# A change to a kernel

A Trainium2 kernel in Tile. Each change is traced through the code before it is run; then its result is given, and at the end why.

## The inputs

From the reference program:

~~~python
D_MODEL = 1024
BATCH = 1
SEQ = 512
DEPTH = 2
CTX_LEN = 256
GRID_W = 64
N_BRANCH = 3
NA_HEADS = 8
NA_DH = 64
NA_KH = 8
NA_KW = 16
MLA_HEADS = 8
MLA_NOPE = 64
MLA_ROPE = 32
MLA_V = 64
MLA_Q_RANK = 384
MLA_KV_RANK = 256
MLA_QBLOCK = 128
LRU_W = 512
LRU_BLOCKS = 8
LRU_BS = LRU_W // LRU_BLOCKS
LRU_C = 8.0
CONV_W = 4
D_FF = 4 * D_MODEL
ROPE_BASE = 10000.0
EPS = 1e-6
NEG = -1e30
NA_WIDTH = NA_HEADS * NA_DH
MLA_WIDTH = MLA_HEADS * MLA_V
MLA_QK = MLA_NOPE + MLA_ROPE
SPLITS = (NA_WIDTH, NA_WIDTH, NA_WIDTH, MLA_Q_RANK, MLA_KV_RANK, MLA_ROPE, LRU_W, LRU_W, N_BRANCH * D_MODEL)
IN_COLS = sum(SPLITS)
kernel_name = "hybrid_na_mla_rglru_prefix_block"
~~~

The reference program's inputs, by name, type and shape:

~~~text
x: float32 [1, 512, 1024]
c: float32 [1, 1024]
ctx: float32 [1, 256, 1024]
c_ctx: float32 [1024]
w_mod: float32 [2, 1024, 6144]
b_mod: float32 [2, 6144]
g_mix: float32 [2, 1024]
g_mlp: float32 [2, 1024]
w_in: float32 [2, 1024, 6304]
na_q_gain: float32 [2, 64]
na_k_gain: float32 [2, 64]
na_rpb: float32 [2, 8, 15, 31]
mla_qa_gain: float32 [2, 384]
w_q_b: float32 [2, 384, 768]
mla_kva_gain: float32 [2, 256]
w_kv_b: float32 [2, 256, 1024]
mla_q_gain: float32 [2, 96]
mla_k_gain: float32 [2, 96]
lru_conv_w: float32 [2, 4, 512]
lru_conv_b: float32 [2, 512]
lru_wa: float32 [2, 2, 8, 64, 64]
lru_ba: float32 [2, 2, 512]
lru_wx: float32 [2, 2, 8, 64, 64]
lru_bx: float32 [2, 2, 512]
lru_lambda: float32 [2, 2, 512]
w_na_o: float32 [2, 512, 1024]
w_mla_o: float32 [2, 512, 1024]
w_lru_o: float32 [2, 512, 1024]
w_o: float32 [2, 1024, 1024]
w_ff1: float32 [2, 1024, 4096]
w_ff2: float32 [2, 4096, 1024]
~~~

## The kernel

This version passes the check below. Parts that the changes do not touch are left out, as marked.

~~~python
import math
from contextlib import ExitStack
import numpy as np
import concourse.bacc as _bacc
import concourse.bass as bass
import concourse.tile as tile
from concourse import mybir
from concourse._compat import with_exitstack
from concourse.bass_utils import run_bass_kernel_spmd
F32 = mybir.dt.float32
F32R = mybir.dt.float32r
BF16 = mybir.dt.bfloat16
# ... lines 13 to 17 left out
LAT = 512
CTX = 256
TOK = LAT + CTX
# ... lines 21 to 23 left out
KT = 8
# ... lines 25 to 93 left out
        for half in range(2):
# ... lines 95 to 105 left out
def _offsets(depth):
    off, at = {}, 0
    for k in _all_keys(depth):
# ... lines 109 to 116 left out
    at = 0
# ... lines 118 to 122 left out
def kernel_body(ctx: ExitStack, tc: tile.TileContext, A: dict, order: list, record: bool, tap=None):
    nc = tc.nc
    ctx.enter_context(tc.manual_schedule())
    depth = A["vec"].shape[0]
    woff, _ = _offsets(depth)
    act, dve, pool, pe = nc.scalar, nc.vector, nc.gpsimd, nc.tensor
    if tap is None:
# ... lines 130 to 147 left out
    SCE = "DPPPPPPP"
# ... lines 149 to 152 left out
    S0 = 3
    TL0 = 6, 12, 5, "DPDPDPDP"
    TL1 = 8, 8, 2, "DDDPDDDP"
    TL4 = 4, 8, 4, "DPDPDPDP"
    TL5 = 8, 10, 2, "DDDDDDDD"
    TL2 = 8, 12, 5, "DPDPDPDP"
    TL3 = 12, 6, 3, "DDDDDDDD"
    SQ0 = None
# ... lines 161 to 169 stand in the diff
    FFR = 1
    LDR = 1
    WOM = ('PD', 'alt')
    FFM = ('PD', 'alt')
    mark = getattr(tap, "mark", lambda *a: None)
    cst = ctx.enter_context(tc.tile_pool(name="cst", bufs=1))
    sml = ctx.enter_context(tc.tile_pool(name="sml", bufs=2))
    wp = ctx.enter_context(tc.tile_pool(name="wp", bufs=1))
    tp = ctx.enter_context(tc.tile_pool(name="tp", bufs=1))
    psp = ctx.enter_context(tc.tile_pool(name="psp", bufs=1, space=bass.MemoryType.PSUM))
    drp = ctx.enter_context(tc.tile_pool(name="drp", bufs=1, space=bass.MemoryType.DRAM))
    cnt = [0]
    def nm(s):
        cnt[0] += 1
        return f"{s}_{cnt[0]}"
    def pg(name, dt=F32):
        return tp.tile([128, TOK], dt, tag="t", bufs=NPG, name=nm(name))
    def ld(name):
        return tp.tile([128, TOK], F32, tag="ld", bufs=4, name=nm(name))
    def dps(name):
        return psp.tile([128, 1024], F32, tag="D", bufs=2, name=nm(name))
    def aps(name):
        return psp.tile([128, 512], F32, tag="A", bufs=4, name=nm(name))
    def small(name, shape, dt=F32, bufs=2):
        return sml.tile(shape, dt, tag=name, bufs=bufs, name=nm(name))
    class Stream:
        def __init__(self):
            self.nraw = self.nsp = self.nget = 0
            self.mode = "PD"
            self.raw, self.hl, self.low, self.defer = {}, {}, None, True
        def load(self, j):
            while self.nraw <= j and self.nraw < len(order):
# ... lines 202 to 205 left out
                t = wp.tile([128, 1024], F32, tag="wr", bufs=NRAW, name=nm("wr"))[:, :a * b]
                nc.sync.dma_start(t, A["wst"][woff[k]:woff[k] + 128 * a * b].rearrange("(p n) -> p n", p=128))
                self.raw[self.nraw] = t
                self.nraw += 1
        def split(self, j):
            while self.nsp <= j and self.nsp < len(order):
                if order[self.nsp] == BAR:
                    return
                self.load(self.nsp)
                t = self.raw.pop(self.nsp)
                a, b = _page_shape(order[self.nsp])
                hi = wp.tile([128, 1024], F32R, tag="wh", bufs=8, name=nm("wh"))[:, :a * b]
                lo = wp.tile([128, 1024], F32R, tag="wh", bufs=8, name=nm("wl"))[:, :a * b]
                mode = self.mode if self.mode != "alt" else ALT[self.nsp % 2]
                if mode[0] == "A":
                    act.activation(hi, t, AF.Copy)
                else:
                    pool.tensor_scalar(hi, t, 1.0, 0.0, op0=ALU.mult, op1=ALU.add)
                self.flush()
                self.low = (dve if mode[1] == "D" else pool, lo, t, hi)
                if not self.defer:
                    self.flush()
                self.hl[self.nsp] = (hi.rearrange("p (a b) -> p a b", a=a), lo.rearrange("p (a b) -> p a b", a=a))
                self.nsp += 1
        def flush(self):
            if self.low is not None:
                eng, lo, t, hi = self.low
                eng.tensor_tensor(out=lo, in0=t, in1=hi, op=ALU.subtract)
                self.low = None
        def get(self, key):
            if record:
                order.append(key)
            assert order[self.nget] == key, (order[self.nget], key)
            self.split(self.nget)
            if self.nsp == self.nget + 1:
                self.flush()
            self.nget += 1
            return self.hl.pop(self.nget - 1)
        def bar(self):
            self.flush()
            if record:
                order.append(BAR)
            assert order[self.nget] == BAR and self.nsp == self.nraw == self.nget
            self.nget = self.nsp = self.nraw = self.nget + 1
        def ahead(self):
            if not record:
                self.split(self.nget + LOOK)
                self.load(self.nget + LOOK + 1)
    W = Stream()
    class Background:
        def __init__(self):
            self.q = []
            self.rate = 1.0
            self.credit = 0.0
        def add(self, g, front=False):
            self.q.insert(0, g) if front else self.q.append(g)
            return g
        def step(self):
            self.credit += self.rate
            while self.credit >= 1:
                self.credit -= 1
                while self.q:
                    if next(self.q[0], self) is self:
                        self.q.pop(0)
                    else:
                        break
        def finish(self, g):
            while g in self.q:
                for _ in self.q[0]:
                    pass
                self.q.pop(0)
            for _ in g:
                pass
    bg = Background()
    ident = cst.tile([128, 128], F32, name="ident")
    ones_f = cst.tile([128, 128], F32, name="ones_f")
    dve.memset(ones_f, 1.0)
    junk = cst.tile([128, TOK], BF16, name="junk")
    junk_a = cst.tile([128, 96], BF16, name="junk_a")
    vec = [cst.tile([128, NV], F32, name=f"vec{i}") for i in range(depth)]
    rep = [cst.tile([128, 64], F32, name=f"rep{i}") for i in range(depth)]
    mods = [cst.tile([128, 2, 48], F32, name=f"mods{i}") for i in range(depth)]
    cT = cst.tile([128, 8, 2], F32, name="cT")
# ... lines 289 to 295 stand in the diff
        for s in streams:
            ps = dps("sB")
            for j in range(KT):
                pe.matmul(ps[:, 128 * j:128 * j + 128], sT[:, j, s:s + 1].to_broadcast([128, 128]), ident, start=True, stop=True)
            act.activation(sB[s], ps[:, :768], AF.Copy)
            act.activation(sB[2][:, 256 * s:256 * s + 256], ps[:, 768:], AF.Copy)
    wscp = []
    def load_sc(n):
        for _ in range(n):
# ... lines 305 to 307 left out
            nc.sync.dma_start(t[:, :c], A["wsc"][:, 768 * j:768 * j + c])
            wscp.append(t)
    nc.sync.dma_start(cT, A["cT"])
    nc.sync.dma_start(ident, A["ident"])
    nc.sync.dma_start(vec[0], A["vec"][0])
    x = []
    for k in range(KT):
        t = pg("x")
        nc.sync.dma_start(t, A["x"][k])
        x.append(t)
    del t
# ... lines 319 to 322 left out
    def mod_group(i, g, streams):
        acc = small("macc", [128, 2, 3, 2])
        tail = ld("mod")
        nc.sync.dma_start(tail, A["wmod"][i, g, 3])
        cur = ld("mod")
        nc.sync.dma_start(cur, A["wmod"][i, g, 0])
        yield
        for j in range(3):
            t = cur
            if j < 2:
                cur = ld("mod")
                nc.sync.dma_start(cur, A["wmod"][i, g, j + 1])
# ... lines 335 to 341 left out
        for s in streams:
            m = mods[i][:, s, 3 * g:3 * g + 3]
# ... lines 344 to 346 left out
    def mods_gen(i):
        for g in range(5 if i == 0 else 0, 16):
            yield from mod_group(i, g, (0, 1) if i < depth - 1 or g < 6 else (0,))
    mbg, cbg = Background(), Background()
    def split_sb(src, hi, lo):
        act.activation(hi, src, AF.Copy)
        dve.tensor_tensor(out=lo, in0=src, in1=hi, op=ALU.subtract)
    def split_ps(ps, hi, lo, scale=None, late=None):
# ... lines 355 to 372 left out
        for _ in range(3):
# ... lines 374 to 378 left out
        for _ in rsqrt_steps(y, ss, n, mul):
# ... lines 380 to 384 left out
    def mm_T(ps, wh, wl, hi, lo, sg, kts, at=None):
# ... lines 386 to 400 left out
    def T_tile(key, hi, lo, sg, name):
        wh, wl = W.get(key)
        ps = dps(name)
        mm_T(ps, wh, wl, hi, lo, sg, KT, at=0)
        return ps
    class Norm:
# ... lines 407 to 411 left out
        def stat(self, k, g, eng=None):
# ... lines 413 to 444 left out
            ps = dps("R") if n > 512 else aps("R")
# ... lines 446 to 448 left out
        def gain(self, k0=0, k1=8):
# ... lines 450 to 455 left out
        def range(self, g):
            return self.groups[g][0][1], self.groups[g][-1][2]
        def scale_x(self, k, g, eng=dve):
            a, b = self.range(g)
            t = pg("xn")
            eng.tensor_tensor(out=t[:, :b - a], in0=self.xs[k][:, a:b], in1=self.R[g][:, :b - a], op=ALU.mult)
            return t
        def shift(self, k, g, t):
            i = self.i
            a, b = self.range(g)
            for s, c, d_ in self.groups[g]:
                pool.tensor_scalar(t[:, c - a:d_ - a], t[:, c - a:d_ - a], self.G[s][:, k:k + 1],
                                   mods[i][:, s, self.shcol + k:self.shcol + k + 1], op0=ALU.mult, op1=ALU.add)
            if self.H[k] is None:
                self.H[k], self.L[k] = pg("h", F32R), pg("l", F32R)
        def split(self, k, g, t):
            a, b = self.range(g)
            split_sb(t[:, :b - a], self.H[k][:, a:b], self.L[k][:, a:b])
        def finish(self, g, wait, gap, engines):
            self.rstd(g)
            for _ in range(wait):
                yield
            self.spread(g)
            yield
            if not self.G:
                self.gain()
            prev = None
            for k in range(KT):
                t = self.scale_x(k, g, pool if engines[k] == "P" else dve)
                self.shift(k, g, t)
                for _ in range(gap):
                    yield
                if prev is not None:
                    self.split(k - 1, g, prev)
                prev = t
            self.split(KT - 1, g, prev)
            yield
    def proj_tok(keys_, hi, lo, toks, N):
        ds_ = []
        for _ in range(2):
            d = dps("pt")
            ds_ += [d[:, 0:512], d[:, 512:1024]]
        ds_ += [aps("pt") for _ in range(toks - 4)]
        kk = 0
        total = sum(_page_shape(k)[0] for k in keys_)
        for key in keys_:
            wh, wl = W.get(key)
            nk = _page_shape(key)[0]
            for k in range(nk):
                for t in range(toks):
                    c = slice(128 * t, 128 * t + 128)
                    o = ds_[t][:, :N]
                    pe.matmul(o, hi[kk][:, c], wh[:, k, :], start=kk == 0, stop=False)
                    pe.matmul(o, hi[kk][:, c], wl[:, k, :], start=False, stop=False)
                    pe.matmul(o, lo[kk][:, c], wh[:, k, :], start=False, stop=kk == total - 1)
                kk += 1
                if k == 0:
                    W.ahead()
                else:
                    W.flush()
# ... lines 516 to 526 stand in the diff
                    j0 = j - 1 if q == 6 else j
                    runs = need.setdefault((p, side), [])
                    if runs and j0 - runs[-1][1] < 8:
                        runs[-1][1] = j
                    else:
                        runs.append([j0, j])
            self.runs = sorted((a, b, ps) for ps, rs in need.items() for a, b in rs)
        def load(self):
            while self.runs and len(self.raw) < NRAW:
                _, last_, (p, side) = self.runs.pop(0)
                k = self.keys[p][side]
                t = wp.tile([128, 1024], F32, tag="wr", bufs=NRAW, name=nm("wr"))
                nc.sync.dma_start(t, A["wst"][woff[k]:woff[k] + 131072].rearrange("(p n) -> p n", p=128))
                self.raw[p, side] = (t, last_)
        def half(self, p, side, h):
            return self.raw[p, side][0][:, 512 * h:512 * h + 512]
        def sums(self, j):
# ... lines 544 to 553 stand in the diff
            if q in (6, 3):
                src = self.f.pop((p, name))
            else:
# ... lines 557 to 574 stand in the diff
        act.activation(t[:, :n], src, AF.Copy)
        eng.tensor_tensor(out=t[:, n:2 * n], in0=src, in1=t[:, :n], op=ALU.subtract)
    def block_tail(nr, g, O, hf, n, w0, wait, gap, engines):
        for _ in range(w0):
            yield
        nr.sum(g)
        nr.rstd(g)
        for _ in range(wait):
            yield
        nr.spread(g)
        yield
# ... lines 586 to 610 stand in the diff
            (pool if engines[k] == "P" else dve).tensor_tensor(out=t, in0=nr.xs[k][:, a:b], in1=nr.R[g][:, :n], op=ALU.mult)
            for s, c, d_ in nr.groups[g]:
                pool.tensor_scalar(t[:, c - a:d_ - a], t[:, c - a:d_ - a], nr.G[s][:, k:k + 1],
# ... lines 614 to 624 stand in the diff
        nr.sum(g)
        yield from nr.finish(g, wait, gap, engines)
    bias_col, bias_w = _bias_layout()
    class Softmax:
        def __init__(self, S, sg, P, bias):
            self.S, self.sg, self.P, self.bias = S, sg, P, bias
            self.l2, self.nmx = small("l2", [128, 2], bufs=6), small("nmx", [128, 1], bufs=6)
        def maxima(self):
            if self.bias is not None:
                (c0, w0), (c1, w1) = self.sg
                m2 = small("m2", [128, 2], bufs=6)
                dve.tensor_tensor_reduce(out=self.P[:, :w0], in0=self.S[:, c0:c0 + w0], in1=self.bias, scale=1.0, scalar=-3.0e38,
                                         op0=ALU.add, op1=ALU.max, accum_out=m2[:, 0:1])
                dve.reduce_max(m2[:, 1:2], self.S[:, c1:c1 + w1], axis=AX)
                dve.tensor_scalar(self.nmx, m2[:, 0:1], m2[:, 1:2], -1.0, op0=ALU.max, op1=ALU.mult)
            else:
                (c0, w), = self.sg
                dve.reduce_max(self.nmx, self.S[:, c0:c0 + w], axis=AX, negate=True)
        def exp(self):
            if self.bias is not None:
                (c0, w0), (c1, w1) = self.sg
                act.activation(self.P[:, :w0], self.P[:, :w0], AF.Exp, bias=self.nmx, accum_out=self.l2[:, 0:1])
                act.activation(self.P[:, w0:w0 + w1], self.S[:, c1:c1 + w1], AF.Exp, bias=self.nmx, accum_out=self.l2[:, 1:2])
            else:
                (c0, w), = self.sg
                act.activation(self.P[:, :w], self.S[:, c0:c0 + w], AF.Exp, bias=self.nmx, accum_out=self.l2[:, 0:1])
        def scale(self):
            w = sum(n for _, n in self.sg)
            if self.bias is not None:
# ... lines 654 to 657 left out
    def attn_groups(kind, h, need_ctx):
        out = []
        for pair in ((0, 1), (2, 3)):
            if kind == "na":
# ... lines 662 to 664 left out
                out.append((h, pair, win, com + [4, 5] + ext, True))
            else:
                out.append((h, pair, [[0, 1, 2, 3]] * 2, [0, 1, 2, 3, 4, 5], False))
        if need_ctx:
            out.append((h, (4, 5), [[], []], [4, 5], False))
        return out
    def v_evac(Vs, t, ps):
        b = 4 * t
        while b < 4 * t + 4:
            e = min(4 * t + 4, (b // 6 + 1) * 6)
            dst = Vs[b // 6][:, 128 * (b % 6):128 * (b % 6) + 128 * (e - b)].rearrange("p (r q d) -> p r q d", q=4, d=64)
            src = ps[:, 64 * (b - 4 * t):64 * (e - 4 * t)].rearrange("p (r q d) -> p r q d", q=2, d=64)
            if e == 4 * t + 4 and b == 4 * t:
                split_ps(src, dst[:, :, 0:4:3, :], dst[:, :, 1:3, :])
# ... lines 679 to 685 left out
    class Pipe:
# ... lines 687 to 704 left out
        def pop(self, take=True, sm=None):
            if sm is None:
                self.scale()
            u = self.pend.pop(0) if take and self.pend else None
            if u is not None:
                for _ in self.t_step(u):
                    pass
            if sm is not None:
                sm.exp()
                self.soft = sm
            self.flush()
            if u is not None:
                while self.vq:
                    self.v_step(self.vq.pop(0))
                if u[1] == 1:
                    self.vq.append(u[0])
# ... lines 721 to 733 left out
        def flush(self):
            for f in self.late:
                f()
            self.late = []
        def s_step(self, u):
# ... lines 739 to 744 left out
            S = dps("S")
# ... lines 746 to 756 left out
            P = pg("P")
# ... lines 758 to 764 left out
        def t_step(self, u):
            st, e = u
            h, pair, win, union, biased = st["g"]
            P = st.pop(("P", e))
# ... lines 769 to 774 left out
            for p_ in range(len(st["hi"])):
                js = [(j - 3 * p_, c) for j, c in mine if j // 3 == p_]
                if not js:
                    continue
                T = aps("T")
# ... lines 780 to 782 left out
                src = T[:, :128 * m].rearrange("p (k q) -> p k q", q=128)
# ... lines 784 to 830 left out
        ps = aps("scp")
# ... lines 832 to 856 left out
        for c, ps in pec.pop(k):
# ... lines 858 to 860 left out
        for (wh, wl), ps in zip(fw, pss):
# ... lines 862 to 866 left out
    def scale_k(k):
        eng = pool if SCE[k] == "P" else dve
        eng.tensor_tensor(out=x[k], in0=x[k], in1=nrm.R[0], op=ALU.mult)
# ... lines 870 to 880 left out
    W.mode = WM0
# ... lines 882 to 912 left out
    W.mode = "PD"
# ... lines 914 to 937 left out
    for i in range(depth):
        last = i == depth - 1
        vc = vec[i]
        nq = LAT if last else TOK
        qt = nq // 128
        sgq, sga = segs(nq), segs(TOK)
# ... lines 944 to 988 left out
        u, uh, ul, gl, hs = [None] * 4, [None] * 4, [None] * 4, [None] * 4, [None] * 4
# ... lines 990 to 1019 left out
        def lru_gen(fp):
# ... lines 1021 to 1024 left out
            r_, g_, s_ = {}, {}, {}
# ... lines 1026 to 1114 left out
        W.defer = DF[0]
        bg.rate = 0.5 if i == 0 else 1
        mbg.rate = MR0 if i == 0 else 0
        if i == 0:
            mgen = mbg.add(mods_gen(0))
# ... lines 1120 to 1128 left out
        bg.rate = 0.5
# ... lines 1130 to 1134 left out
        bg.rate = 0.8 if last else 0.6
# ... lines 1136 to 1145 left out
        mbg.rate = MR1 if i == 0 else 0
# ... lines 1147 to 1197 left out
        def na_prep(pr):
            qk = na["qk", pr // 2]
            res = []
            for nme, toks in (("q", qt), ("k", 6)):
                a, b = pg(nme + "Th", F32R), pg(nme + "Tl", F32R)
                for c0, c1 in segs(128 * toks):
                    T = aps("qkT")
# ... lines 1205 to 1267 left out
        W.defer = DF[2]
        mbg.rate = MR4 if i == 0 else 0
        gate_align()
        W.mode = "PP"
        bg.rate = 1
# ... lines 1273 to 1326 left out
        def m_T(dst, view, kts, toks, gcol):
            for k in range(kts):
                T = dps("mT")
# ... lines 1330 to 1336 left out
        bg.rate = 4.0 / gq
        cbg.rate = 16 // gq
# ... lines 1339 to 1342 left out
        cbg.rate = 1
# ... lines 1344 to 1348 left out
        def mla_proj(half):
# ... lines 1350 to 1383 left out
            def chain():
                eng = pool if half else dve
# ... lines 1386 to 1423 left out
        def mla_prep(h):
            res = ml["T", h] = [0, 96]
            for nme, toks in (("q", qt), ("k", 6)):
                pgs = ml[nme, h // 4]
                a, b = pg(nme + "Th", F32R), pg(nme + "Tl", F32R)
                for c0, c1 in segs(128 * toks):
                    T = aps("qkT")
# ... lines 1431 to 1438 left out
        bg.rate = 1
        gate_tile()
        chs.append(mla_proj(1))
        mqT = mkT = None
        bg.add(mla_prep(0))
        while gdone[0] < 24 * gq:
            gate_tile()
        bg.finish(bg.add(iter(())))
        hi = lo = None
        def branch_src(b):
            oh, ol = [], []
            for f in range(4):
                if b < 2:
                    t = pg("or")
                    nc.sync.dma_start(t[:, :nq], o_d[i][4 - 4 * b + f][:, :nq])
# ... lines 1454 to 1456 left out
                split_sb(t[:, :nq], a[:, :nq], c[:, :nq])
                oh.append(a)
                ol.append(c)
                if f % 2:
                    yield
            src[b] = (oh, ol)
        src = {}
# ... lines 1464 to 1466 left out
        def mla_o(h):
            if o_mla[h // 2] is None:
                o_mla[h // 2] = pg("o_mla")
            return o_mla[h // 2]
        def mla_fill():
            bg.step()
            mbg.step()
        pipe = Pipe(LA, lambda h: ml["T", h], lambda h: ml["V", h // 4], None, mla_o, mla_fill)
        mbg.rate = MR2
        mbg.add(chs[1])
        for h in range(8):
            if h == 3:
                mbg.finish(chs[1])
            if h == 7:
                bg.add(s0)
            pg_ = bg.add(mla_prep(h + 1), front=True) if h < 7 else None
            pipe.feed(attn_groups("mla", h, not last))
            if pg_ is not None:
                bg.finish(pg_)
            ml.pop(("T", h))
            if h == 3:
                del ml["q", 0], ml["k", 0]
# ... lines 1489 to 1494 stand in the diff
        th = {}
        steps = [(b, g0, m) for b, g0 in ((0, 0), (1, 16), (2, 8)) for m in range(8)]
# ... lines 1497 to 1503 stand in the diff
            b, g0, m = steps[s]
            th_load(s)
            th_load(s + 1)
            if m % 2 == 0:
                wcur[0] = W.get(("br", i, b, m // 2))
            wh, wl = wcur[0]
            m2 = m % 2
            ps = dps("br")
            mm_T(ps, wh[:, 4 * m2:4 * m2 + 4], wl[:, 4 * m2:4 * m2 + 4], src[b][0], src[b][1], sgq, 4,
                 at=0 if m2 == 0 else None)
            t = th.pop(s)
            if b == 0:
                y[m] = pg("y")
                dve.scalar_tensor_tensor(out=y[m][:, :nq], in0=t[:, :nq], scalar=1.0, in1=ps[:, :nq],
                                         op0=ALU.add, op1=ALU.mult)
                return
            dve.scalar_tensor_tensor(out=t[:, :nq], in0=t[:, :nq], scalar=1.0, in1=ps[:, :nq], op0=ALU.add, op1=ALU.mult)
            if b == 1:
                pool.tensor_tensor(out=y[m][:, :nq], in0=y[m][:, :nq], in1=t[:, :nq], op=ALU.add)
            else:
                (pool if YE[m] == "P" else dve).tensor_tensor(out=y[m][:, :nq], in0=y[m][:, :nq], in1=t[:, :nq], op=ALU.add)
                yh[m], yl[m] = pg("yh", F32R), pg("yl", F32R)
                split_sb(y[m][:, :nq], yh[m][:, :nq], yl[m][:, :nq])
                y[m] = None
        bg.rate = 1
        bg.finish(s0)
# ... lines 1530 to 1532 left out
        bg.finish(dg)
# ... lines 1534 to 1539 left out
        while 1 not in src:
            bg.step()
        bg.add(s1, front=True)
        for s in range(8, 16):
# ... lines 1544 to 1546 left out
            nc.sync.dma_start(t[:, :nq], A["x"][k][:, :nq] if i == 0 else x_d[k])
            x.append(t)
        bg.finish(s1)
        for s in range(16, 24):
            branch_tile(s)
        o_mla = src = None
        mark(f"L{i} wo")
        W.defer = DF[4]
        g1h = small("g1h", [128, 2, 8])
        for s in range(1 if last else 2):
            dve.tensor_scalar(g1h[:, s, :], mods[i][:, s, 16:24], 0.5, None, op0=ALU.mult)
        grp = (((0, 0, 256),), ((0, 256, 512),)) if last else even
# ... lines 1559 to 1574 stand in the diff
            seq.append((BLEAD[i] - 1, 2))
            for p in pairs:
                for q in (6, 5, 7, 3, 4) if p < BLEAD[i] else (1, 3, 6, 5, 7, 2, 4):
                    if q != 3:
                        seq.append((p, q))
                    elif prev is not None:
                        seq.append((prev, 3))
                prev = p
            seq.append((prev, 3))
        nf = None
        for g, parts in enumerate(grp):
            a, b = parts[0][1], parts[-1][2]
            W.mode = WOM[g]
            bg.rate = WOR
            for m in range(8):
                ps = T_tile(("o", i, m), yh, yl, ((a, b),), "wo")
                for s, p0, p1 in parts:
# ... lines 1592 to 1597 stand in the diff
                        BW.load()
                    else:
                        W.bar()
                        BW.ahead(1)
            if g == 0:
                nf = bg.add(block_tail(nrm2, 0, O[0], hf, n, *TB0) if BLK[i] else norm_tail(nrm2, 0, *(TL0, TL4)[i]), front=True)
        bg.finish(nf)
        yh = yl = None
        tap(f"x1{i}", x, None)
        W.mode = "PD"
        mark(f"L{i} mlp")
        if BLK[i]:
            nf = bg.add(block_tail(nrm2, 1, O[0], hf, n, *TB1), front=True)
# ... lines 1611 to 1638 stand in the diff
                ld_ = lead(p)
                h0, h1 = slice(0, n), slice(n, 2 * n)
                if q == 1:
                    X = st["X"] = pg("bx")
                    act.activation(X[:, h1] if ld_ else X[:, h0], st["b"][:, :n], AF.Copy)
                elif q == 2 and ld_:
                    act.activation(st["X"][:, h0], st.pop("b")[:, :n], AF.Relu)
                    square(j, st["X"][:, h0], False)
                elif q == 2:
                    add(st["X"][:, h0], st.pop("a"), st["X"][:, h0])
                    square(j, st["X"][:, h0])
                elif q == 6:
                    Y = st["Y"] = pg("by")
                    if ld_:
                        add(Y[:, h0], st["b"], st["X"][:, h1])
                    else:
                        act.activation(Y[:, h0], st["b"][:, :n], AF.Copy)
                elif q == 7:
                    Y = st["Y"]
                    if ld_:
                        add(Y[:, h1], st["b"], st["X"][:, h1])
                    else:
                        act.activation(Y[:, h1], st["b"][:, :n], AF.Copy)
                    add(Y[:, h1], st["c"], Y[:, h1])
                    square(j, Y[:, h1])
                elif q == 4 and ld_:
                    add(st["X"][:, h1], st.pop("b"), st["X"][:, h1])
                    square(j, st["X"][:, h1])
                elif q == 4:
                    act.activation(st["X"][:, h1], st.pop("b")[:, :n], AF.Relu)
                    square(j, st["X"][:, h1], False)
                elif q == 3:
# ... lines 1671 to 1772 stand in the diff
                fresh = bank not in st
                if fresh:
                    st[bank] = dps("fc") if bank == "c" else aps("f" + bank)
                ps = st[bank][:, :n]
                for k in range(4):
                    for i_, (w0, b0) in enumerate(((0, 0), (0, n), (512, 0))):
                        pe.matmul(ps, wt[:, w0 + 128 * k:w0 + 128 * k + 128], B[k][:, b0:b0 + n],
# ... lines 1780 to 1799 stand in the diff
            for g, parts in enumerate(two):
                a, b = parts[0][1], parts[-1][2]
                W.mode = FFM[g]
                bg.rate = FFR
                for m in range(8):
                    ps = T_tile(("ff2", i, 3, m), uh, ul, ((a, b),), "f2")
                    for s, p0, p1 in parts:
                        dve.scalar_tensor_tensor(out=x[m][:, p0:p1], in0=ps[:, p0 - a:p1 - a], scalar=mods[i][:, s, 40 + m:41 + m],
                                                 in1=x[m][:, p0:p1], op0=ALU.mult, op1=ALU.add)
                    if g == 0:
                        pool.dma_start(x_d[m], x[m][:, :LAT])
# ... lines 1811 to 1813 left out
            bg.finish(nf)
            pend_fin = bg.add(norm_tail(nxt, 1, *TL3), front=True)
            uh = ul = None
            W.mode = "PD"
# ... lines 1818 to 1820 left out
        W.defer = DF[5]
# ... lines 1822 to 1824 left out
        bg.rate = LDR
        nxt = None if last else Norm(i + 1, x, V_GMIX, 8, 0, two)
        for c in range(4):
            uh, ul, ut = [None] * 8, [None] * 8, [None] * 8
            def ff1(m, sg):
                ps = T_tile(("ff1", i, 8 * c + m), h2, l2_, sg, "f1")
                a, b = sg[0][0], sg[-1][1]
                if uh[m] is None:
                    uh[m], ul[m] = pg("uh", F32R), pg("ul", F32R)
# ... lines 1834 to 1837 left out
                split_sb(t[:, a:b], uh[m][:, a:b], ul[m][:, a:b])
            m0 = 0
            if c == 0:
                for m in range(LEAD):
                    ff1(m, (nrm2.range(0),))
                bg.finish(nf)
                bg.rate = 0.5
                for m in range(LEAD):
                    ff1(m, (nrm2.range(1),))
                m0 = LEAD
                if not last:
                    spread_c()
                    mgen = mbg.add(mods_gen(i + 1))
                    mbg.rate = 0.3
            for m in range(m0, 8):
                ff1(m, sgq)
# ... lines 1854 to 1857 left out
                    ps = T_tile(("ff2", i, c, m), uh, ul, sgq, "f2")
# ... lines 1859 to 1871 left out
                    ps = T_tile(("ff2", i, c, m), uh, ul, ((a, b),), "f2")
# ... lines 1873 to 1882 left out
        W.mode = "PD"
        tap(f"x2{i}", x, None)
        nrm = nxt
def _host(a):
    f = np.float32
    depth = a["w_in"].shape[0]
# ... lines 1889 to 1984 left out
~~~

## The check

Each version is built for the chip and then run in the instruction-level simulator with its race detector on. The run must end, and the outputs must be finite and agree with the reference within bounds. A version can fail by a data race, a semaphore race, a deadlock, NaN or inf, wrong values, a read of memory that it has not written, or a refusal by the build. The simulator fills memory that was never written with NaN and refuses most reads of bytes that still belong to an earlier tile. Tile gives a tile its slot at its first write; tiles of one tag take their slots in the order in which the code first writes them, while other ready work may be reordered; a deadlock over slots is found when the kernel is built.

## Change 1, to the kernel above

~~~diff
--- before.py
+++ after.py
@@ -161,9 +161,9 @@
     SQ1 = None
     ALT = ("AD", "PD")
     BLK = (True, False)
-    BLEAD = (5, 5)
+    BLEAD = (6, 6)
     BAHEAD = 5
-    BLOAD, BSPLIT = 6, 3
+    MB0, MB1 = 0.35, 0.2
     TB0 = 6, 8, 4, "DPDPDPDP"
     TB1 = 5, 4, 1, "DPDPDPDP"
     WOR = 1
@@ -289,7 +289,7 @@
     th_d = [drp.tile([24, 128, TOK], F32, name=f"th_d{i}") for i in range(depth)]
     o_d = [drp.tile([8, 128, TOK], F32, name=f"o_d{i}") for i in range(depth)]
     x_d = drp.tile([8, 128, LAT], F32, name="x_d")
-    u_d = [drp.tile([16, 3, 128, TOK], F32, name=f"u_d{i}") for i in range(depth)]
+    u_d = [drp.tile([16, 2, 128, TOK], F32, name=f"u_d{i}") for i in range(depth)]
     def spread_c(streams=(0, 1)):
         if not sB:
             sB[:] = [pg("sB") for _ in range(3)]
@@ -516,11 +516,10 @@
                 tick()
         return ds_
     BLOCKS = {1: ("w11", "11"), 2: ("w12", "21"), 3: ("s4", "22"), 4: ("w22", "4"), 5: ("s1", "1"), 6: ("s2", "2"), 7: ("s3", "3")}
-    U_AT = {"11": (0, 0), "21": (0, 1), "1": (1, 0), "22": (1, 1), "2": (2, 0), "3": (2, 1), "4": None}
     class BlockWeights:
         def __init__(self, seq, keys):
             self.seq, self.keys = seq, keys
-            self.n, self.t, self.raw, self.f = 0, {}, {}, {}
+            self.n, self.t, self.raw, self.f, self.late = 0, {}, {}, {}, []
             need = {}
             for j, (p, q) in enumerate(seq):
                 for side in {1: (0,), 2: (0,), 4: (1,), 5: (1,), 6: (0, 1), 7: (0,)}.get(q, ()):
@@ -544,10 +543,10 @@
             if j < len(self.seq) and self.seq[j][1] == 6:
                 p = self.seq[j][0]
                 w11, w21, w22 = self.half(p, 0, 0), self.half(p, 1, 0), self.half(p, 1, 1)
-                pool.tensor_tensor(out=w11, in0=w11, in1=w21, op=ALU.subtract)
+                dve.tensor_tensor(out=w11, in0=w11, in1=w21, op=ALU.subtract)
                 s2 = self.f[p, "s2"] = pg("s2")[:, :512]
-                pool.tensor_tensor(out=s2, in0=w22, in1=w11, op=ALU.subtract)
-                pool.tensor_tensor(out=w21, in0=w21, in1=w22, op=ALU.add)
+                dve.tensor_tensor(out=s2, in0=w22, in1=w11, op=ALU.subtract)
+                dve.tensor_tensor(out=w21, in0=w21, in1=w22, op=ALU.add)
         def split(self, j):
             p, q = self.seq[j]
             name = BLOCKS[q][0]
@@ -557,18 +556,26 @@
                 src = self.half(p, q in (4, 5), q in (2, 4))
             if q == 6:
                 s4 = self.f[p, "s4"] = pg("s4")[:, :512]
-                pool.tensor_tensor(out=s4, in0=self.half(p, 0, 1), in1=src, op=ALU.subtract)
+                dve.tensor_tensor(out=s4, in0=self.half(p, 0, 1), in1=src, op=ALU.subtract)
             t = self.t[p, name] = wp.tile([128, 1024], F32R, tag="wh", bufs=8, name=nm(name))
-            split_block(t, 512, src)
+            pool.tensor_scalar(t[:, :512], src, 1.0, 0.0, op0=ALU.mult, op1=ALU.add)
+            self.late.append((t, src))
         def ahead(self, j):
             while self.n <= j and self.n < len(self.seq):
                 self.load()
+                self.flush()
+                self.split(self.n)
                 self.sums(self.n + 1)
-                self.split(self.n)
                 self.raw = {k: v for k, v in self.raw.items() if v[1] > self.n}
                 self.load()
                 self.n += 1
+        def flush(self):
+            while self.late:
+                t, src = self.late.pop()
+                dve.tensor_tensor(out=t[:, 512:], in0=src, in1=t[:, :512], op=ALU.subtract)
         def get(self, j):
+            if self.n == j + 1:
+                self.flush()
             p, q = self.seq[j]
             return self.t.pop((p, BLOCKS[q][0]))
     def split_block(t, n, src, eng=dve):
@@ -586,25 +593,11 @@
         if not nr.G:
             nr.gain()
         a, b = nr.range(g)
-        def finish(k):
-            kk = k % 4
-            if g == 0:
-                name = ("11", "21")[k // 4]
-                O[name][kk] = pg("h" + name, F32R)
-                split_block(O[name][kk], n, hf[0, kk][:, n * (k // 4):n * (k // 4) + n])
-            elif k >= 4:
-                h0, h1, h2_ = hf.pop((0, kk)), hf.pop((1, kk)), pg("hs")
-                b11, b21, b12, b22, b2, b3 = (t[:, c:c + n] for t in (h0, h1, h2_) for c in (0, n))
-                for eng, o, p, q in ((pool, b3, b22, b12), (dve, b12, b12, b11), (dve, b2, b22, b12), (pool, b21, b21, b2)):
-                    eng.tensor_tensor(out=o, in0=p, in1=q, op=ALU.subtract)
-                yield
-                for j, (name, src, eng) in enumerate((("2", b2, dve), ("1", b12, dve), ("3", b3, pool), ("4", b21, pool), ("22", b22, dve))):
-                    O[name][kk] = pg("h" + name, F32R)
-                    split_block(O[name][kk], n, src, eng)
-                    if j % 2:
-                        yield
+        def blk(name, kk, src):
+            O[name][kk] = pg("h" + name, F32R)
+            split_block(O[name][kk], n, src)
         prev = None
-        for k in range(KT) if g == 0 else (0, 4, 1, 5, 2, 6, 3, 7):
+        for k in range(KT):
             if k < 4:
                 hf[g, k] = pg("hf")
             t = hf[g, k % 4][:, n * (k // 4):n * (k // 4) + n]
@@ -614,11 +607,46 @@
                                    mods[nr.i][:, s, nr.shcol + k:nr.shcol + k + 1], op0=ALU.mult, op1=ALU.add)
             for _ in range(gap):
                 yield
-            if prev is not None:
-                yield from finish(prev) or ()
-            prev = k
-        yield from finish(prev) or ()
-        yield
+            if g == 0:
+                if prev is not None:
+                    blk(("11", "21")[prev[0] // 4], prev[0] % 4, prev[1])
+                prev = k, t
+        if g == 0:
+            blk("21", 3, prev[1])
+            yield
+            return
+        sub = lambda o, p, q: dve.tensor_tensor(out=o, in0=p, in1=q, op=ALU.subtract)
+        b11, b21, b12, b22 = ([hf[g_, k][:, c:c + n] for k in range(4)] for g_ in range(2) for c in (0, n))
+        b2 = []
+        for k in range(4):
+            if k % 2 == 0:
+                t2, t1 = pg("hs"), pg("hs")
+            b2.append((t2[:, n * (k % 2):n * (k % 2) + n], t1[:, n * (k % 2):n * (k % 2) + n]))
+            sub(b2[k][1], b12[k], b11[k])
+            sub(b2[k][0], b22[k], b2[k][1])
+            yield
+        del t1, t2
+        for k in range(4):
+            blk("2", k, b2[k][0])
+            yield
+        for k in range(4):
+            blk("1", k, b2[k][1])
+            b2[k] = b2[k][0]
+            yield
+        for k in range(4):
+            sub(b12[k], b22[k], b12[k])
+            blk("3", k, b12[k])
+            yield
+        for k in range(4):
+            sub(b21[k], b21[k], b2[k])
+            blk("4", k, b21[k])
+            b2[k] = b21[k] = b12[k] = b11[k] = None
+            yield
+        for k in range(4):
+            blk("22", k, b22[k])
+            hf.pop((0, k)), hf.pop((1, k))
+            b22[k] = None
+            yield
     def norm_tail(nr, g, w0, wait, gap, engines):
         for _ in range(w0):
             yield
@@ -1489,6 +1517,10 @@
             if h == 5:
                 del ml["V", 0]
         mark(f"L{i} branches")
+        if not last:
+            spread_c()
+            mgen = mbg.add(mods_gen(i + 1))
+            mbg.rate = MB0
         W.defer = DF[3]
         W.mode = "PD"
         y, yh, yl = [None] * 8, [None] * 8, [None] * 8
@@ -1497,7 +1529,7 @@
         def th_load(s):
             if s < 24 and s not in th:
                 b, g0, m = steps[s]
-                th[s] = ld("thr")
+                th[s] = pg("thr")
                 nc.sync.dma_start(th[s][:, :nq], th_d[i][g0 + m][:, :nq])
         wcur = [None]
         def branch_tile(s):
@@ -1559,16 +1591,12 @@
         nrm2 = Norm(i, x, V_GMLP, 32, 24, grp)
         if BLK[i]:
             n = nq // 2
-            pairs = list(range(16 + 4 * (4 if last else 3)))
-            oset = lambda p: 0 if p < 16 else 1 + (p - 16) // 4
-            O = [{name: [None] * 4 for name in U_AT} for _ in range(5)]
+            pairs = list(range(16))
+            O = [{name: [None] * 4 for name in ("11", "21", "1", "2", "3", "4", "22")}]
             hf = {}
             def bkeys(p):
-                if p < 16:
-                    m = 8 * (p // 4) + p % 4
-                    return ("ff1", i, m), ("ff1", i, m + 4)
-                c, m = divmod(p - 16, 4)
-                return ("ff2", i, c, m), ("ff2", i, c, m + 4)
+                m = 8 * (p // 4) + p % 4
+                return ("ff1", i, m), ("ff1", i, m + 4)
             seq, prev = [], None
             for p in range(BLEAD[i]):
                 seq += [(p, 1), (p - 1, 2)] if p else [(p, 1)]
@@ -1592,6 +1620,8 @@
                     dve.scalar_tensor_tensor(out=x[m][:, p0:p1], in0=ps[:, p0 - a:p1 - a], scalar=g1h[:, s, m:m + 1],
                                              in1=x[m][:, p0:p1], op0=ALU.mult, op1=ALU.add)
                 nrm2.stat(m, g, SQ0 if g else None)
+                if g and m == 4 and not last:
+                    mbg.rate = 0
                 if BLK[i] and g and m >= 6:
                     if m == 6:
                         BW = BlockWeights(seq, [bkeys(p) for p in range(len(pairs))])
@@ -1611,28 +1641,21 @@
             bg.rate = LDR
             uses = {}
             for j, (p, q) in enumerate(seq):
-                uses.setdefault((oset(p), BLOCKS[q][1]), []).append(j)
-            loads, splits = {}, {}
-            for (o, name), js in uses.items():
-                if o:
-                    loads.setdefault(js[0] - BLOAD, []).append((o, name))
-                    splits.setdefault(js[0] - BSPLIT, []).append((o, name))
+                uses.setdefault((0, BLOCKS[q][1]), []).append(j)
             todo = {}
             later = lambda j, f: todo.setdefault(j, []).append(f)
             S = {}
             nlead = 2 * BLEAD[i]
             lead = lambda p: p < BLEAD[i]
-            dmul = lambda t: pool.tensor_tensor(out=t, in0=t, in1=t, op=ALU.mult)
             def square(j, t, relu=True):
                 if relu:
                     later(j + 1, lambda: act.activation(t, t, AF.Relu))
-                later(j + 1, lambda: dmul(t))
+                later(j + 1, lambda: act.activation(t, t, AF.Square))
             def add(out, ps, t):
                 dve.tensor_tensor(out=out, in0=ps[:, :n], in1=t, op=ALU.add)
             def store(p):
-                for slot, k in enumerate("XYZ"):
-                    if k in S[p]:
-                        act.dma_start(u_d[i][p, slot][:, :2 * n], S[p][k][:, :2 * n])
+                for h, k in enumerate("XY"):
+                    nc.sync.dma_start(u_d[i][p, h][:, :2 * n], S[p][k][:, :2 * n])
                 del S[p]
             def evac1(j, p, q):
                 st = S.setdefault(p, {})
@@ -1671,102 +1694,39 @@
                     X, Y = st["X"], st["Y"]
                     add(Y[:, h0], st.pop("c"), Y[:, h0])
                     square(j, Y[:, h0])
-                    def sums():
-                        Z = st["Z"] = pg("bz")
-                        for o, a, b in ((Z[:, h1], Y[:, h1], Y[:, h0]), (Y[:, h0], Y[:, h0], X[:, h0]), (Z[:, h0], Y[:, h1], Y[:, h0])):
-                            pool.tensor_tensor(out=o, in0=a, in1=b, op=ALU.subtract)
-                    if last or p < 12:
-                        later(j + 1, sums)
-                    later(j + 4, lambda: store(p))
-            def xadd(m, h, src):
-                for s, a, b in grp[h]:
-                    dve.scalar_tensor_tensor(out=x[m][:, a:b], in0=src[:, a - h * n:b - h * n], scalar=mods[i][:, s, 40 + m:41 + m],
-                                             in1=x[m][:, a:b], op0=ALU.mult, op1=ALU.add)
-            def evac2(j, p, q):
-                st = S.setdefault(p, {})
-                c, m = divmod(p - 16, 4)
-                if q == 1:
-                    st["X"], st["Y"] = pg("bx"), pg("by")
-                    act.activation(st["X"][:, :n], st["b"][:, :n], AF.Copy)
-                elif q == 2:
-                    add(st["X"][:, :n], st.pop("a"), st["X"][:, :n])
-                    xadd(m, 0, st["X"][:, :n])
-                elif q == 6:
-                    act.activation(st["X"][:, n:2 * n], st["b"][:, :n], AF.Copy)
-                elif q == 7:
-                    Y = st["Y"][:, :n]
-                    act.activation(Y, st["b"][:, :n], AF.Copy)
-                    add(Y, st["c"], Y)
-                    xadd(m + 4, 1, Y)
-                elif q == 4:
-                    xadd(m + 4, 0, st.pop("b"))
-                    if c == 3:
-                        nc.sync.dma_start(A["out"][m + 4], x[m + 4][:, :LAT])
-                elif q == 3:
-                    X = st["X"][:, n:2 * n]
-                    add(X, st.pop("c"), X)
-                    xadd(m, 1, X)
-                    if c == 3:
-                        nc.sync.dma_start(A["out"][m], x[m][:, :LAT])
-                    del S[p]
-            mgen, uf = None, {}
-            plain = [] if last else [0, 0]
-            uh, ul = [None] * 8, [None] * 8
-            def plain_load():
-                k = plain[0]
-                if k < 8:
-                    plain[0] += 1
-                    uf[k] = pg("uf")
+                    later(j + 2, lambda: store(p))
+            uf, um = {}, {}
+            def u_load(t):
+                if t < 32:
+                    uf[t] = pg("uf")
+                    c, k = divmod(t, 8)
                     for h in range(2):
-                        nc.sync.dma_start(uf[k][:, n * h:n * h + n], u_d[i][12 + k % 4, h][:, n * (k // 4):n * (k // 4) + n])
-            def plain_split():
-                k = plain[1]
-                if k < 8:
-                    plain[1] += 1
-                    uh[k], ul[k] = pg("uh", F32R), pg("ul", F32R)
-                    t = uf.pop(k)[:, :nq]
-                    act.activation(uh[k][:, :nq], t, AF.Copy)
-                    (pool if k % 2 else dve).tensor_tensor(out=ul[k][:, :nq], in0=t, in1=uh[k][:, :nq], op=ALU.subtract)
+                        nc.sync.dma_start(uf[t][:, n * h:n * h + n], u_d[i][4 * c + k % 4, h][:, n * (k // 4):n * (k // 4) + n])
+            def u_split(t):
+                if t < 32:
+                    um[t] = pg("uh", F32R), pg("ul", F32R)
+                    v = uf.pop(t)[:, :nq]
+                    split_sb(v, um[t][0][:, :nq], um[t][1][:, :nq])
             for j, (p, q) in enumerate(seq):
                 for f in todo.pop(j, ()):
                     f()
                 if j == nlead:
                     bg.finish(nf)
                     bg.rate = 0.5
-                if not last and j == nlead + 5 * BLEAD[i] + 4:
-                    spread_c()
-                    mgen = mbg.add(mods_gen(i + 1))
-                    mbg.rate = 0.3
+                if j == nlead + 5 * BLEAD[i]:
+                    mbg.rate = MB1
                 BW.ahead(j + BAHEAD)
-                for o, name in loads.get(j, ()):
-                    for nme in ("21", "2") if name == "4" else (name,):
-                        for k in range(4):
-                            if k % 2 == 0:
-                                t = pg("uf")
-                            v = t[:, n * (k % 2):n * (k % 2) + n]
-                            slot, h = U_AT[nme]
-                            nc.sync.dma_start(v, u_d[i][4 * (o - 1) + k, slot][:, n * h:n * h + n])
-                            uf.setdefault((o, name), []).append(v)
-                    del t, v
-                for o, name in splits.get(j, ()):
-                    vs = uf.pop((o, name))
-                    if name == "4":
-                        for k in range(4):
-                            pool.tensor_tensor(out=vs[k], in0=vs[k], in1=vs[4 + k], op=ALU.subtract)
-                    for k in range(4):
-                        O[o][name][k] = pg("u" + name, F32R)
-                        split_block(O[o][name][k], n, vs[k], pool)
-                    del vs
-                if not last and j >= len(seq) - 8:
-                    if j == len(seq) - 4:
-                        W.mode = FFM[0]
+                e = j - len(seq)
+                if e >= -8:
+                    if e == -4:
+                        W.mode = "PD"
                         W.bar()
-                    if j >= len(seq) - 4:
-                        W.split(W.nget + (j - len(seq) + 4) // 2) if not record else None
-                    plain_load()
-                    if j >= len(seq) - 6:
-                        plain_split()
-                o, name = oset(p), BLOCKS[q][1]
+                    if e >= -4 and not record:
+                        W.split(W.nget + (e + 4) // 2)
+                    u_load(e + 8)
+                    if e >= -6:
+                        u_split(e + 6)
+                o, name = 0, BLOCKS[q][1]
                 wt, B = BW.get(j), O[o][name]
                 st = S.setdefault(p, {})
                 bank = "b" if q in (1, 6, 7, 4) or q == 2 and lead(p) else "a" if q == 2 else "c"
@@ -1780,20 +1740,28 @@
                                   start=fresh and k == 0 and i_ == 0, stop=k == 3 and i_ == 2, skip_group_check=True)
                     if k % 2:
                         tick()
-                (evac1 if p < 16 else evac2)(j, p, q)
-                if lead(p) and q == 1:
-                    pass
+                evac1(j, p, q)
                 del wt, B, ps, st
                 if uses[o, name][-1] == j:
                     del O[o][name]
             for j in sorted(todo):
                 for f in todo[j]:
                     f()
-            if last:
-                break
-            while plain[1] < 8:
-                plain_load()
-                plain_split()
+            u_split(6)
+            u_split(7)
+            for c in range(3):
+                uh, ul = zip(*(um.pop(8 * c + k) for k in range(8)))
+                for m in range(8):
+                    ps = T_tile(("ff2", i, c, m), uh, ul, sgq, "f2")
+                    for s, (a, b) in enumerate(sgq):
+                        dve.scalar_tensor_tensor(out=x[m][:, a:b], in0=ps[:, a:b], scalar=mods[i][:, s, 40 + m:41 + m],
+                                                 in1=x[m][:, a:b], op0=ALU.mult, op1=ALU.add)
+                    u_load(8 * c + 8 + m)
+                    if m:
+                        u_split(8 * c + 7 + m)
+                u_split(8 * c + 15)
+                uh = ul = None
+            uh, ul = zip(*(um.pop(24 + k) for k in range(8)))
             mbg.finish(mgen)
             sB.clear()
             nxt = Norm(i + 1, x, V_GMIX, 8, 0, two)
~~~

### Trace

1. Inventory, in diff order.
- Constants: `BLEAD` 5 to 6; `BLOAD, BSPLIT` go; `MB0, MB1` come.
- `u_d`: three slots per pair become two.
- `BlockWeights`: `late` list and `flush`; `sums` moves after `split` and from Pool to DVE; high halves (tag `wh`) on Pool, low halves deferred on DVE.
- `block_tail`: `finish(k)` replaced by stages over all four k (tag `t`: `hf`, `hs`, seven `O` sets).
- `spread_c()` and `mods_gen(i + 1)` start at "branches", so three `sB` pages (tag `t`) live from there; `thr` moves from tag `ld` to tag `t`.
- `pairs` shrinks to 16, one `O` set; ff2 goes through plain `T_tile` with `uf`, `uh`, `ul`.
- mlp: squares on ACT, `store` on the sync queue at j+2, `evac2` gone, loads of u in the last eight trips.

2. Order of the lead with `BLEAD = 6`. Indices: 0 (0,1), 1 (1,1), 2 (0,2), 3 (2,1), ... 9 (5,1), 10 (4,2), 11 (5,2). Hence `nlead` = 12. Then 12 (0,6), 13 (0,5), 14 (0,7), 15 (0,4), 16 (1,6), 17 (1,5), 18 (1,7), 19 (0,3), 20 (1,4), 21 (2,6). Pair 0 side 0 has last lead use 2 and next start 11; 9 is not below 8, so it gets a second run and a fresh load. If that load came early it would carry the same bytes. No fault.

3. Does `sums` overwrite a half that a deferred subtraction still needs? `ahead` does `flush`, `split(n)`, `sums(n + 1)`. For a later pair the order is (p,1), (prev,3), (p,6). At (p,1) `late` holds w11. The next trip flushes it before `sums` of (p,6) writes `w11`. At (prev,3) `late` holds the `s4` page of another pair. For pair 0, index 11 holds half 1 of pair 5. Each `late` source is untouched by the next `sums`; `sums` on DVE follows the DVE subtraction, and Tile orders the Pool copy. Closed.

4. Last trips of the weights: `n` reaches len(seq) at j = len-6, leaving one entry in `late`. `get(len-1)` meets `self.n == j + 1` and flushes before the matmul. At e = -4 four block tiles of `wh` plus two from `W.split` make 6 of 8; at e = -2, two plus four. Closed.

5. Algebra of the tail. Old: b3 = b22-b12, b12 = b12-b11, b2 = b22-b12, b21 = b21-b2. New: `b2[k][1]` = b12-b11, `b2[k][0]` = b22 minus that, later b12 = b22-b12 with the original b12, then b21-b2. The same five sources result. n = 384, so two blocks fill a 768-column page.

6. `u_d`: X and Y go to slots 0 and 1. `u_load` reads pair 4c+k%4, slot h, half k//4, as the removed `plain_load` did. The final squares are emitted at j+1 and the store at j+2, with the sorted `todo` drained before ff2. Pairs 12 to 15 are loaded only in the c = 2 pass. Values and order hold; Tile tracks the DRAM tile.

7. Operands: the new Pool ops read and write SBUF only (`t[:, :512]`, raw halves, pages). ACT squares are SBUF pages. PSUM operands stay on ACT and DVE. Closed.

8. Pages of tag `t` in the second tail. `bg.rate = LDR` = 1 and two `tick()` calls per j give about 24 steps over the 12 lead trips. The tail yields 5 + 4 + 1, then 8, then 4 per stage: 37 steps stand before the last `blk("4", ...)`. So `bg.finish(nf)` at j = 12 forces the rest, after all six lead `X` pages were taken (`st["X"] = pg("bx")` at q = 1, held until `store`).

9. Live pages at `blk("4", 3, ...)`:
- `O`: 11, 21, 2, 1, 3, 4 = 24.
- `hf`: 8, if a page is held until its key is popped, which is only in the "22" stage.
- `hs`: 1, the second `t2`.
- `x`: 8. `sB`: 3, if all three are held until the clear after `mbg.finish(mgen)`.
- lead `X`: 6.
- `s4` of pairs 0 and 1: 2, because `ahead(16)` at j = 11 has split index 16 and index 19 has not been split. `s2` of pair 1 in `late` may add one.
Total 52 without R or `s2`.

10. The same count before the change, each page again held until its name drops: at the last `O["22"]` of the old tail, `O` 28, h0, h1, h2_ 3, `x` 8, `X` 5, `s4` 2 = 46. The demand rises by six pages. NPG is not printed, so a bound is needed.

11. Bytes per partition. A page is 768 x 4 = 3072; 52 pages are 159744. `wh` is 8 x 4096 = 32768. `ld` is 4 x 3072 = 12288. NRAW is at least 3: at index 15 `(0,1)`, `(1,0)` and `(1,1)` are all needed, 12288 bytes. The sum is 217088. The Trainium skill's SBUF page gives 224 KiB active less 16 KiB of DMA scratch, about 208 KiB = 212992. Without `cst` and `sml` the 52 pages already exceed it, so an unchanged NPG that built cannot be 52.

12. Could releases come earlier, at last access rather than when the name drops? Then h0[k] goes once `blk("4", k)` is done, and the peak is `O` 21 + `hf` 8 + `hs` 2 = 31 at k = 0 of "4", total 50: 153600 + 57344 = 210944. That leaves about 2,000 bytes. `cst` alone needs ident 512, ones 512, junk 1536, junk_a 192, rep 512, mods 768: 4032 bytes. It still does not fit.

13. Can other ready work free a page while ACT waits for a slot for `O["4"]`? `O` sets last until pair 15; lead `X` pages wait for `store`, which needs `Y`, a page later in the same tag order; `sB` waits for the modulation work of the next layer, behind these stages. `hf[0, k]` waits for its own `4` block and `hf[1, k]` for the `22` blocks, which themselves need slots. Splitting index 19 early could return one `s4` page, not enough. The wait closes on itself.

14. The move of `thr` to tag `t` adds two pages at "branches", beside y, the branch sources, reloaded x and `sB`. Its total depends on lines left out; not needed for the finding.

15. Weighing: data order, algebra, store/load pairing and engine legality close. The one finding is the page demand of the staged tail together with six lead pages and three early `sB` pages: about 50 to 52 against a pool that cannot hold so many. It is a slot cycle found at build, independent of timing. The uncertainty is in the hidden NPG, the hidden `tick`, and the hidden line that allocates the reloaded x. The forecast is a deadlock.

Verdict before the run: it deadlocks (chance of passing: 33 in 100).

### Result

The version deadlocked.

~~~text
DeadlockException: Deadlock detected!
Tile wr_2042_10795 (needed by I-10796, InstDMACopy from kernel.py::538) is waiting for a slot of tag 'wr' of pool 'wp' (bufs=3); all of that tag's slots are held by wr_1997_10559, wr_2006_10635, wr_2013_10665.
Tile h3_2027_10735 (needed by I-10736, InstActivation from kernel.py::582) is waiting for a slot of tag 't' of pool 'tp' (bufs=46); all of that tag's slots are held by bx_1973_10421, bx_1977_10441, bx_1986_10502, bx_1994_10550, bx_2003_10607, bx_2010_10656, h11_1926_10151, h11_1935_10189, h11_1937_10209, h11_1943_10240, h1_2022_10718, h1_2023_10721, h1_2024_10724, h1_2025_10727, h21_1948_10266, h21_1953_10293, h21_1954_10310, h21_1955_10313, h2_2018_10698, h2_2019_10707, h2_2020_10712, h2_2021_10715, h3_2026_10731, hf_1916_10101, hf_1922_10131, hf_1927_10154, hf_1936_10192, hf_1992_10536, hf_1 [cut]
If the tiles on a line above must be live at the same time, raise bufs= for their tag or give some of them another tag.
  line 1948, in kernel: build(nc, host)
  line 1942, in build: with tile.TileContext(nc) as tc:
~~~

## Trying a fix

Steps 8, 9 and 15 found it. The message supplies `bufs=46`: the staged tail stops at `h3_2027`, its second "3" block, with six `bx` pages held. Even finished, `O` 28, `x` 8, `bx` 6, `sB` 2, `s4` 2 and the `s2` page still in `late` make 47. The `wr` line is a consequence.

~~~diff
--- before.py
+++ after.py
@@ -561,4 +561,6 @@
             pool.tensor_scalar(t[:, :512], src, 1.0, 0.0, op0=ALU.mult, op1=ALU.add)
             self.late.append((t, src))
+            if q == 6:
+                self.flush()
         def ahead(self, j):
             while self.n <= j and self.n < len(self.seq):
@@ -621,16 +623,17 @@
         for k in range(4):
             if k % 2 == 0:
-                t2, t1 = pg("hs"), pg("hs")
-            b2.append((t2[:, n * (k % 2):n * (k % 2) + n], t1[:, n * (k % 2):n * (k % 2) + n]))
-            sub(b2[k][1], b12[k], b11[k])
-            sub(b2[k][0], b22[k], b2[k][1])
+                t2 = pg("hs")
+            b2.append(t2[:, n * (k % 2):n * (k % 2) + n])
+            sub(b11[k], b12[k], b11[k])
+            sub(b2[k], b22[k], b11[k])
             yield
-        del t1, t2
+        del t2
         for k in range(4):
-            blk("2", k, b2[k][0])
+            blk("2", k, b2[k])
             yield
         for k in range(4):
-            blk("1", k, b2[k][1])
-            b2[k] = b2[k][0]
+            blk("1", k, b11[k])
+            sub(b21[k], b21[k], b2[k])
+            b2[k] = None
             yield
         for k in range(4):
@@ -639,12 +642,12 @@
             yield
         for k in range(4):
-            sub(b21[k], b21[k], b2[k])
             blk("4", k, b21[k])
-            b2[k] = b21[k] = b12[k] = b11[k] = None
+            hf.pop((0, k))
+            b21[k] = b11[k] = None
             yield
         for k in range(4):
             blk("22", k, b22[k])
-            hf.pop((0, k)), hf.pop((1, k))
-            b22[k] = None
+            hf.pop((1, k))
+            b22[k] = b12[k] = None
             yield
     def norm_tail(nr, g, w0, wait, gap, engines):
@@ -1623,4 +1626,5 @@
                 if g and m == 4 and not last:
                     mbg.rate = 0
+                    sB.clear()
                 if BLK[i] and g and m >= 6:
                     if m == 6:
@@ -1715,4 +1719,5 @@
                     bg.rate = 0.5
                 if j == nlead + 5 * BLEAD[i]:
+                    spread_c()
                     mbg.rate = MB1
                 BW.ahead(j + BAHEAD)
~~~

`sB` is dropped while its generator pauses and filled again at j = 42. The tail then peaks at 29 pages of `O` and `hf`; with `x` 8, `bx` 6 and `s4` 2 that is 45. At j = 16 the early flush of `s2` keeps the total at 46. Later trips stay within 46. The main risk is that the paused generator, in left-out lines, keeps an `sB` page, or that another page is held there. Chance of passing: 66 in 100.

The patched version passed the check.

The patched version passed the check, which supports the page count; it was not run on a chip. The patch cures the fault. The hunks were not tested apart, so the early flush of `s2` is not proven necessary. It gives up the deferred low half of `s2` and adds a second `spread_c()`. If `BLK` were false for a layer that is not last, its plain path would add `mods_gen(i + 1)` twice; that remains to mend.

## Why change 1 failed

A tile waits until a slot of its tag is free, as the message says. It becomes a deadlock when whatever would free one stands behind the waiting write. Before the change the old tail finished one k at a time and dropped its `hf` pages there, one fewer lead page was held, and `spread_c()` came after the tail. Those three kept the demand within the pool.

On a chip. The build stops while the instructions are being ordered, so no program exists and nothing reaches a chip.

The trace in hindsight. The forecast of a deadlock was right. Steps 8, 9 and 13 decided it: the pages are all in one tag, with no release ahead of the request. The build stops sooner than the place counted, in stage "3" and not in stage "4". The message settles the hidden NPG, and step 10's count for the old tail equals it; steps 11 and 12 only bounded it. Step 11's "at least 3" for NRAW was also a bound, and the message agrees with it. Step 8 rested on the left-out `tick`. Step 14 left the move of `thr` open; the patched version keeps that move and passes.

To carry over. When a change merges per-item work into whole stages or takes long-lived pages earlier, count the tag's live pages at each stage, and use the same count on the passing kernel as an estimate of the unseen `bufs`.
